# A change to a kernel

A Trainium2 kernel in raw Bass. Each change is traced through the code before it is run; then its result is given, and at the end why.

## The inputs

From the reference program:

~~~python
D_MODEL = 2048
BATCH = 1
SEQ = 256
DEPTH = 1
HEAD_DIM = 128
N_MIX_HEADS = D_MODEL // HEAD_DIM
A_HEADS = N_MIX_HEADS // 4
B_HEADS = (N_MIX_HEADS - A_HEADS) // 2
C_HEADS = N_MIX_HEADS - A_HEADS - B_HEADS
A_DK = HEAD_DIM
A_DV = HEAD_DIM
A_W = A_HEADS * A_DK
B_W = B_HEADS * HEAD_DIM
C_W = C_HEADS * HEAD_DIM
MIX_W = A_W + B_W + C_W
IN_SPLITS = [A_W, A_W, A_W, A_W, B_W, B_W, B_W, B_HEADS, C_W, C_W, C_W]
IN_COLS = sum(IN_SPLITS)
A_CHUNK = 64
B_Q_BLOCK = 128
C_BLOCK = 256
C_TOPK = 3
C_Q_BLOCK = 64
D_FF = 5632
CONV_W = 3
PLE_DIM = 256
EPS = 1e-6
TINY = 1e-30
NEG = -1e30
MIX_WIDTH = D_MODEL
BLOCK = 128
SWA_HEADS = 16
SWA_KV_HEADS = 2
SWA_HEAD_DIM = 64
SWA_GROUP = SWA_HEADS // SWA_KV_HEADS
WINDOW = 128
REL_BUCKETS = 32
REL_MAX_DIST = 128
MLA_HEADS = 8
MLA_Q_RANK = 384
MLA_KV_RANK = 128
MLA_NOPE_DIM = 128
MLA_ROPE_DIM = 64
MLA_V_DIM = 128
MLA_QK_DIM = MLA_NOPE_DIM + MLA_ROPE_DIM
ROPE_THETA = 10000.0
D_FF_2 = 4 * D_MODEL
OFF_SWA_Q = 0
def setup_inputs(seed=0):
    out = dict(first_inputs(seed))
    for name, value in second_inputs(seed + 1).items():
        if name != "x":
            out[name + "_2"] = value
    return out
def setup_inputs(seed=0):
    import zlib
    import numpy as np
    out = dict(_drawn_inputs(seed))
    spreads = {}
    factors = {'attn_norm': 3.946,
     'fox_bf': 4.395,
     'hgrn_onorm': 8.0,
     'fox_qnorm': 8.0,
     'fox_knorm': 8.0,
     'moba_qnorm': 8.0,
     'moba_knorm': 8.0,
     'ffn_norm': 4.233,
     'conv_b': 8.0,
     'ple_norm': 64.0,
     'b_mod_2': 5.096,
     'attn_norm_g_2': 8.0,
     'swa_sinks_2': 200.0,
     'rel_bias_2': 12.301,
     'mla_q_norm_g_2': 31.587,
     'mla_kv_norm_g_2': 38.469,
     'mlp_norm_g_2': 22.836,
     'final_norm_g_2': 21.845}
    for name, (base, spread) in spreads.items():
        noise = np.random.default_rng([zlib.crc32(name.encode()), seed]).standard_normal(out[name].shape)
        drawn = base * np.exp(spread * noise) if base else spread * noise
        out[name] = __import__('jax').numpy.asarray(drawn.astype(out[name].dtype))
    for name, factor in factors.items():
        out[name] = (out[name] * factor).astype(out[name].dtype)
    return out
~~~

## The kernel

This version passes the check below. Parts that the changes do not touch are left out, as marked.

~~~python
from contextlib import ExitStack
import numpy as np
import concourse.bass as bass
from concourse import mybir
F32 = mybir.dt.float32
F32R = mybir.dt.float32r
ACT = mybir.ActivationFunctionType
ALU = mybir.AluOpType
AX = mybir.AxisListType
P = 128
T = 256
DM = 2048
KB = DM // P
# ... lines 14 to 18 left out
D_FF = 5632
D_FF2 = 8192
SWA_H, SWA_D, SWA_KV = 16, 64, 2
MLA_H, MLA_N, MLA_R = 8, 128, 64
MLA_QR, MLA_KVR = 384, 128
REL = 32
# ... lines 25 to 40 stand in the diff
LOOK = 3
NMOD = 2 * 6 * KB
MOD_SLOTS = 2
COLS = {}
# ... lines 45 to 51 stand in the diff
def stages(*names):
    return {n: i + 1 for i, n in enumerate(names)}
class Counts:
    def __init__(self, eng, **start):
        self.eng, self.n, self.i, self.per = eng, dict(start), None, {}
    def val(self, name, value):
        step = self.per.get(name, 0)
        return value + self.i * step if step else value
    def loop(self, times, body, **per):
        before = dict(self.n)
        with self.eng.Fori(0, times) as i:
            self.i, self.per = i, per
            body()
        up = {k: self.n[k] - before[k] for k in self.n}
        assert all(up[k] == per.get(k, 0) for k in up), (up, per)
        self.i, self.per = None, {}
        for k in up:
            self.n[k] = before[k] + times * up[k]
# ... lines 70 to 74 left out
def build(nc, a):
    ctx = ExitStack()
    with ctx:
        base = [16512]
        def at(name, shape, off_kb, dt=F32):
            return nc.alloc_sbuf_tensor_at(name, shape, dt, offset=base[0] + int(off_kb * 1024))
# ... lines 81 to 88 left out
        x = at("x", [P, KB, T], 80)
        xs = at("xs", [P, KB, 2, T], 96, F32R)
        mix = at("mix", [P, KB, T], 128)
        sec = at("sec", [P, 37, T], 144)
        S0, S1 = 0, 19
        ident = at("ident", [P, P], 181)
        ones = at("ones", [P, P], 181.5)
        dist = at("dist", [P, T], 182)
# ... lines 97 to 103 stand in the diff
        gsc = at("gsc", [P, 2], 187.375)
        sil = at("sil", [P, 2048], 144)
        T0 = 187.5
# ... lines 107 to 127 left out
        perm = at("perm", [P, P], T0 + 19)
        rtmp = at("rtmp", [P, 2, T], T0 + 3)
        relb = at("relb", [REL + 1, SWA_H], T0)
# ... lines 131 to 143 stand in the diff
        s_round, s_split, s_used, s_evac = map(sem, ("hi_rounded", "lo_ready", "half_used", "block_taken"))
        s_modl = [sem(f"mod_loaded{i}") for i in range(MOD_SLOTS)]
        s_modu, s_mod = sem("mod_used"), sem("mod_ready")
        s_dch, s_ach = sem("dve_chain"), sem("act_chain")
# ... lines 148 to 162 left out
        s_conv, s_gel, s_hy, s_hh, s_h = map(sem, ("conv_ready", "gelu_ready", "h_ready", "h_hi_ready", "h_pair_ready"))
        s_ps, s_pled = map(sem, ("ple_sigmoid", "ple_added"))
        s_fin, s_out = map(sem, ("final_ready", "out_stored"))
        block = ctx.enter_context(nc.Block())
        cols = lambda name: par[:, COLS[name][0]:COLS[name][0] + COLS[name][1]]
        col = lambda name, k=0: par[:, COLS[name][0] + k:COLS[name][0] + k + 1]
# ... lines 169 to 177 stand in the diff
        FIRST["end"] = (u0, b0)
        assert u0 == UNITS
        J_FOX, J_MOBA, J_SWA, J_MLA = 0, 2 * B_H, 2 * (B_H + C_H), 2 * (B_H + C_H + SWA_H)
# ... lines 181 to 183 left out
        n = 0
        for name, k in (("attn", 16), ("mix", 16), ("ffn", 16), ("p", 2), ("ple", 16), ("attn2", 16),
                        ("cq", 4), ("mix2", 16), ("mlp2", 16)):
            XS[name] = n
            n += k
        DONE = {"out": FIRST["ffn1"][1], "ffn1": FIRST["plep"][1], "out2": FIRST["ffn2"][1], "ffn2": FIRST["end"][1]}
        H0 = CH * NC1
        HN_FOX, HN_MOBA, HN_MLA = 0, 6, 12
        def gemm_blocks(kind, h):
            if kind == "full":
                return [(0, [(t, 8 * h + t) for t in range(8)], h == 0, h == 1)]
            if kind == "eight":
                return [(h, [(t, t) for t in range(8)], True, True)]
            if kind == "quad":
# ... lines 198 to 203 left out
        NBLK = {"full": 1, "eight": 2, "quad": 4, "uq": 4, "oct": 8, "one": 8}
        GAIN_XS = {N_ATTN: "attn", N_FFN: "ffn", N_PLE: "ple", N_ATTN2: "attn2", N_MLP2: "mlp2"}
# ... lines 206 to 211 left out
        assert MOBA_N + 7 <= 2 * U_C and MOBA_J + 2 * C_H + JOB_LAG <= 2 * U_OUT
# ... lines 213 to 215 left out
        def share(n, i, first, end):
            i, m = i - first, end - first
# ... lines 218 to 263 left out
        def _(sp):
            sp.dma_start(x[:, :, :], a["x"]).then_inc(s_x, 16)
            for dst, src in ((par[:, :], a["par"]), (ident[:, :], a["ident"]),
                             (dist[:, :], a["dist"]), (causal[:, :], a["causal"])):
                sp.dma_start(dst, src).then_inc(s_par, 16)
# ... lines 269 to 287 left out
        def _(pool):
# ... lines 289 to 291 left out
            with pool.Fori(0, NMOD // MOD_SLOTS - 1) as i:
                for n in range(MOD_SLOTS):
                    pool.wait_ge(s_modu, i * MOD_SLOTS + n + 1)
# ... lines 295 to 301 left out
            for g in range(4):
# ... lines 303 to 305 left out
                for h in range(4):
                    src = bass.AP(tensor=rel_dram.tensor, offset=g * P * 1536 + h * 384 + P - 1,
                                  ap=[[1536 - 1, P], [1, T]])
                    pool.dma_start(tbias[:, 4 * g + h, :], src).then_inc(s_rb, 16)
# ... lines 310 to 312 left out
        def _(pe):
            c = Counts(pe, h=0, b=0, hp=0)
            def unit(kind, src, xwait=None, between=None):
                for half in range(2):
                    if between:
                        between(half)
                    hh, b = c.n["h"], c.n["b"]
                    pe.wait_ge(s_split, c.val("h", hh + 1))
                    hi, lo = wh[:, hh % HS, :], wl[:, hh % HS, :]
                    for bi, tiles, first, last in gemm_blocks(kind, half):
                        if first and b + bi >= 4:
                            pe.wait_ge(s_evac, c.val("b", b + bi - 3))
                        out = PS[(b + bi) % 4]
                        for n, (t, k) in enumerate(tiles):
                            if xwait is not None and (half == 0 or kind == "full"):
                                pe.wait_ge(s_xs, xwait + k + 1)
                            w = slice(t * P, (t + 1) * P)
                            s, e = first and n == 0, last and n == len(tiles) - 1
                            pair = src[:, k, :, :].rearrange("p a t -> p (a t)")
                            if e and not s:
                                nc.tensor.matmul(out[:, 0:T], lo[:, w], src[:, k, 0, :], start=False, stop=False)
                                m = nc.tensor.matmul(out[:, :], hi[:, w], pair, start=False, stop=True)
                            else:
                                nc.tensor.matmul(out[:, :], hi[:, w], pair, start=s, stop=e)
                                m = nc.tensor.matmul(out[:, 0:T], lo[:, w], src[:, k, 0, :], start=False,
                                                     stop=e, skip_group_check=e)
                    m.then_inc(s_used, 1)
                    c.n["h"] += 1
                c.n["b"] += NBLK[kind]
            def fulls(n, name):
                unit("full", xs, XS[name])
                for j in range(1, n - (n - 1) // 4 * 4):
                    unit("full", xs)
                c.loop((n - 1) // 4, lambda: [unit("full", xs) for _ in range(4)], h=8, b=4)
# ... lines 347 to 436 left out
            def fox(i):
                head_sums(HN_FOX, i)
                if 0 <= i - FOX_V < B_H // 2:
                    pe.wait_ge(s_evac, FIRST["C"][1])
                    v_transposes(0, sec[:, S0 + 2 * B_H:S0 + 3 * B_H, :], i - FOX_V)
# ... lines 442 to 446 left out
            for u in range(U_C):
                unit("full", xs, between=lambda q: fox(2 * u + q))
            def moba(i):
                if i == 0:
                    pe.wait_ge(s_evac, FIRST["out"][1])
                    pe.wait_ge(s_oe, J_MOBA)
                    for g in range(C_H // 2):
                        v_transposes(3, sec[:, S1 + 2 * C_H:S1 + 3 * C_H, :], g)
# ... lines 455 to 457 left out
            def eights(name, between):
                for u in range(U_OUT):
                    unit("eight", xs[:, 0:8, :, :], XS[name] if u == 0 else None, lambda q: between(2 * u + q))
                unit("eight", xs[:, 8:16, :, :], XS[name] + 8)
                for u in range(1, U_OUT):
                    unit("eight", xs[:, 8:16, :, :])
            eights("mix", moba)
            norm(N_FFN)
# ... lines 466 to 480 stand in the diff
            fulls(U_PLEG, "ple")
            norm(N_ATTN2)
            def swa(i):
# ... lines 484 to 493 left out
                if i == LAT:
# ... lines 495 to 501 left out
                    for t in range(2):
                        m = nc.tensor.transpose(PS[7][:, qt(t)], sec[:, SWA_V, qt(t)], ident[:, :])
# ... lines 504 to 511 left out
            for u in range(U_IN2):
                unit("full", xs, XS["attn2"] if u == 0 else None, lambda q: swa(2 * u + q))
            for u in range(U_UQ):
                unit("uq", xs, XS["cq"] if u == 0 else None, lambda q: swa(2 * (U_IN2 + u) + q))
            pe.wait_ge(s_xs, XS["cq"] + 4)
            for u in range(U_UKV):
                unit("one", xs[:, 3:4, :, :], between=lambda q: swa(2 * (U_IN2 + U_UQ + u) + q))
            def mla(i):
                if i == 0:
                    pe.wait_ge(s_cs, 32)
                    pe.wait_ge(s_evac, FIRST["out2"][1])
                    pe.wait_ge(s_oe, J_MLA)
                if i < len(ROPE):
                    if i >= 2:
                        pe.wait_ge(s_kvr, i - 1)
                    nc.tensor.matmul(PS[4 + i % 2][:, 0:T], perm[:, :], sec[:, ROPE[i], :],
# ... lines 528 to 530 left out
                for j in mla_steps(i):
                    if j == 0:
                        pe.wait_ge(s_kvr, len(ROPE))
# ... lines 534 to 542 stand in the diff
            norm(N_FINAL)
        @block.scalar
        def _(act):
            c = Counts(act, h=0, g=0, y=0)
            def rnd(h):
                if h < 2 * UNITS:
# ... lines 549 to 552 left out
                    if h >= HS:
                        act.wait_ge(s_used, c.val("h", h - HS + 1))
                    nc.scalar.activation(wh[:, h % HS, :], raw[:, u % RAW, (h % 2) * 1024:(h % 2 + 1) * 1024],
                                         ACT.Copy).then_inc(s_round, 1)
            def step(after=None, between=None):
                for q in range(2):
                    rnd(c.n["h"] + LOOK)
                    c.n["h"] += 1
                    if after and q == 0:
                        after()
                    if between:
                        between(q)
            def steps(n):
                for _ in range(n):
                    step()
            def norm(n, name=None):
                if n:
                    act.wait_ge(s_evac, DONE[name]) if name in DONE else act.wait_ge(s_pled, KB)
# ... lines 571 to 576 left out
                if n != N_FINAL:
                    for k in range(KB):
                        act.wait_ge(s_yn, KB * n + k + 1)
# ... lines 580 to 670 left out
            def fox(i):
# ... lines 672 to 677 left out
                if i == FOX_V + 1:
                    act.wait_ge(s_fv, 1)
                    nc.scalar.activation(gtmp[:, :], sec[0:B_H, S0 + 18, :], ACT.Abs).then_inc(s_fa, 1)
# ... lines 681 to 690 left out
                head_norm(HN_MOBA, S1, i - MOBA_N)
            for u in range(U_C):
                step(between=lambda q: fox(2 * u + q))
# ... lines 694 to 699 left out
            def eights(phase, first_done, jobs_done, between):
                act.wait_ge(s_oe, first_done)
                his(phase, [mix[:, k, :] for k in range(8)])
                for u in range(U_OUT):
                    step(between=lambda q: between(2 * u + q))
                act.wait_ge(s_oe, jobs_done)
                his(phase, [mix[:, k, :] for k in range(8, KB)], 8)
                c.loop(U_OUT // 4, lambda: steps(4), h=8)
            eights("out", J_MOBA, J_SWA, moba)
            act.wait_ge(s_xs, XS["mix"] + 16)
            act.dma_start(mix[:, 0:2, :], a["p"]).then_inc(s_p, 16)
            norm(N_FFN, "out")
# ... lines 712 to 736 stand in the diff
            act.wait_ge(s_used, 2 * FIRST["pleg"][0])
            norm(N_PLE, "ffn1")
            def sigmoid(j):
                act.wait_ge(s_evac, FIRST["pleg"][1] + j + 1)
                nc.scalar.activation(yf[:, j % 2, :], yf[:, j % 2, :], ACT.Sigmoid).then_inc(s_ps, 1)
            for j in range(U_PLEG):
                step((lambda: sigmoid(j - 1)) if j else None)
            sigmoid(U_PLEG - 1)
            norm(N_ATTN2)
            def swa(i):
# ... lines 747 to 754 left out
                if i == LAT:
                    act.wait_ge(s_evac, FIRST["in2"][1] + CKV + 1)
                    nc.scalar.activation(hsq4[:, :, :], sec[:, CQ:CQ + 4, :], ACT.Square).then_inc(s_hsq, 1)
# ... lines 758 to 768 left out
            for u in range(U_IN2):
                step(between=lambda q: swa(2 * u + q))
            his("uq", [sec[:, CQ + k, :] for k in range(4)])
            for u in range(U_IN2, U_IN2 + U_UQ + U_UKV):
                step(between=lambda q: swa(2 * u + q))
# ... lines 774 to 776 left out
                for j in mla_steps(i):
                    job_step(J_MLA, mla_job, 2 * MLA_H, j)
# ... lines 779 to 789 stand in the diff
            c = Counts(dve, h=0, b=0, c=0, m=0, g=0, y=0, l=0)
            def link(*ins):
                for i in ins:
                    i.then_inc(s_dch, 1)
                c.n["c"] += len(ins)
                dve.wait_ge(s_dch, c.val("c", c.n["c"]))
            def sub(h):
                if h < 2 * UNITS:
                    dve.wait_ge(s_round, c.val("h", h + 1))
                    nc.vector.tensor_tensor(wl[:, h % HS, :], raw[:, (h // 2) % RAW, (h % 2) * 1024:(h % 2 + 1) * 1024],
                                            wh[:, h % HS, :].bitcast(F32), ALU.subtract).then_inc(s_split, 1)
            def half(before=None, after=None):
                if before:
                    dve.wait_ge(s_used, c.val("h", c.n["h"]))
                    before()
                sub(c.n["h"] + LOOK)
                if after:
                    after()
                c.n["h"] += 1
            def tail(before):
                dve.wait_ge(s_used, c.val("h", c.n["h"]))
                before()
# ... lines 812 to 814 left out
            def take(dst):
                nc.vector.tensor_reduce(dst, bank()[:, :].rearrange("p (a t) -> p t a", a=2), AX.X, ALU.add
                                        ).then_inc(s_evac, 1)
            def add_blocks(ks, gate=None):
                bs = [bank() for _ in ks]
                for q in range(2):
                    ins = []
                    for k, b in zip(ks, bs):
                        if gate is None:
                            ins.append(nc.vector.tensor_tensor(x[:, k, :], b[:, q * T:(q + 1) * T], x[:, k, :], ALU.add))
                        else:
                            ins.append(nc.vector.scalar_tensor_tensor(x[:, k, :], b[:, q * T:(q + 1) * T],
                                                                      gate[:, k:k + 1], x[:, k, :], ALU.mult, ALU.add))
                    if q == 0:
                        link(*ins)
                    else:
                        for i in ins:
                            i.then_inc(s_evac, 1)
            def mods(n, where=None):
                dst = modp if where is None else modt
                for j in range(n):
                    m = c.n["m"]
                    v = 16 * (m // 2 + 1)
                    dve.wait_ge(s_modl[m % 2], v + c.i * (8 * c.per["m"]) if c.per else v)
                    o = m if where is None else where + j
                    nc.vector.tensor_tensor_reduce(out=modraw[:, m % 2, :], in0=modraw[:, m % 2, :],
                                                   in1=cb[:, (m % 2) * 1024:(m % 2 + 1) * 1024],
# ... lines 842 to 848 stand in the diff
                tail(lambda: ev(n - 1))
            def eights(name, jobs_done, between, gate=None, nmod=0):
                for part in range(2):
# ... lines 852 to 855 left out
                    for i in range(2 * U_OUT):
                        half((lambda: add_blocks([i - 1], gate)) if i else None,
                             after=lambda: (mods(nmod * (i % 2)) if part else between(i)))
                    tail(lambda: add_blocks([KB - 1], gate))
            def lo(x0, k, src):
                dve.wait_ge(s_yh, x0 + k + 1)
                nc.vector.tensor_tensor(xs[:, k, 1, :], src, xs[:, k, 0, :].bitcast(F32), ALU.subtract).then_inc(s_xs, 1)
            def inv_var(dst, src, n):
                link(nc.vector.tensor_scalar(dst, src, 1.0 / n, EPS, ALU.mult, ALU.add))
                return nc.vector.reciprocal(dst, dst)
            def norm(n, gain, shift=None):
# ... lines 867 to 869 left out
                for k in range(KB + 2):
                    if k < KB and n == N_FINAL:
                        nc.vector.scalar_tensor_tensor(mix[:, k, :], x[:, k, :], gain[:, k:k + 1], rstd[:, :],
                                                       ALU.mult, ALU.mult).then_inc(s_fin, 1)
                    elif k < KB:
# ... lines 875 to 918 left out
                        m = nc.vector.tensor_scalar(small[:, 4 * q:4 * q + 1], top, d["sink"], -1.0, ALU.max, ALU.mult)
# ... lines 920 to 970 left out
            def hgrn(i):
# ... lines 972 to 990 left out
                if i == 5:
                    dve.wait_ge(s_ha, HA["ln"])
                    nc.vector.tensor_tensor(f4, f4, kq[:, :, :], ALU.add).then_inc(s_hv, 1)
# ... lines 994 to 1022 left out
                if i == LV0 + 3 * len(LEVELS) + 2:
                    dve.wait_ge(s_hp, HP["var"])
                    link(*[nc.vector.tensor_scalar(kkf[:, 512 * g:512 * (g + 1)], PS[4 + g][:, :], 1.0 / HD, EPS,
                                                   ALU.mult, ALU.add) for g in range(2)])
                    nc.vector.reciprocal(kkf, kkf).then_inc(s_hv, 1)
                if i == LV0 + 3 * len(LEVELS) + 3:
                    dve.wait_ge(s_ha, HA["rstd"])
                    link(*[nc.vector.scalar_tensor_tensor(mixf[:, 512 * g:512 * (g + 1)], PS[6 + g][:, :], cols("onorm"),
# ... lines 1031 to 1033 left out
            fulls(U_B, lambda j: take(sec[:, S0 + j, :]), between=hgrn)
            link(nc.vector.tensor_scalar(gsc[:, 0:1], cols("fq"), HD ** -0.5, None, ALU.mult),
                 nc.vector.tensor_scalar(gsc[:, 1:2], cols("mq"), HD ** -0.5, None, ALU.mult))
            z = sec[0:B_H, S0 + 18, :]
            def fox(i):
                head_norm(HN_FOX, S0, gsc[:, 0:1], cols("fk"), i)
                if i == FOX_V:
                    nc.vector.tensor_scalar(z, z, cols("bf")[0:B_H, :], None, ALU.add).then_inc(s_fv, 1)
                if i == FOX_V + 2:
                    dve.wait_ge(s_fa, 2)
                    link(nc.vector.tensor_scalar(z, z, 0.0, None, ALU.min))
                    nc.vector.tensor_scalar(gtmp[:, :], gtmp[:, :], 1.0, None, ALU.add).then_inc(s_fv, 1)
                if i == FOX_V + 4:
                    dve.wait_ge(s_fa, 3)
                    link(nc.vector.tensor_tensor(z, z, gtmp[:, :], ALU.subtract))
                    link(nc.vector.tensor_tensor_scan(fnp[:, 0, qt(0)], ones[0:B_H, :], z[:, qt(0)], 0.0, ALU.mult, ALU.add))
                    link(nc.vector.tensor_tensor_scan(fnp[:, 0, qt(1)], ones[0:B_H, :], z[:, qt(1)], fnp[:, 0, P - 1:P],
                                                      ALU.mult, ALU.add))
                    nc.vector.tensor_scalar(fnp[:, 1, :], fnp[:, 0, :], -1.0, None, ALU.mult).then_inc(s_qk, 1)
# ... lines 1053 to 1059 stand in the diff
            dve.wait_ge(s_oe, J_MOBA)
# ... lines 1061 to 1076 stand in the diff
                if y >= 2:
                    dve.wait_ge(s_hy, c.val("y", y - 1))
                take(up[:, j % 2, :])
                dve.wait_ge(s_evac, c.val("b", c.n["b"]))
                dve.wait_ge(s_gel, c.val("y", y + 1))
                if y >= 2:
                    dve.wait_ge(s_h, c.val("y", y - 1))
                nc.vector.tensor_tensor(yf[:, y % 2, :], up[:, j % 2, :], gel[:, j, :], ALU.mult).then_inc(s_hy, 1)
                c.n["y"] += 1
            def h_lo(buf, j):
                l = c.n["l"]
                dve.wait_ge(s_hh, c.val("l", l + 1))
                nc.vector.tensor_tensor(hs[:, buf, j, 1, :], yf[:, l % 2, :], hs[:, buf, j, 0, :].bitcast(F32),
                                        ALU.subtract).then_inc(s_h, 1)
                c.n["l"] += 1
            def units(n, ev, first=None, lo_first=None, h_lo_of=None, nmod=0, m0=None):
# ... lines 1093 to 1126 stand in the diff
                for hf in range(2):
                    o = 8 * u + 4 * hf
                    half((lambda: [take(mix[:, o - 4 + q, :]) for q in range(4)]) if o else None)
            tail(lambda: [take(mix[:, 12 + q, :]) for q in range(4)])
            norm(N_PLE, cols("ple"))
            def ple_in(j):
                take(yf[:, j % 2, :])
            def ple_add(j):
                dve.wait_ge(s_ps, j + 1)
                link(nc.vector.tensor_tensor(up[:, 1, :], yf[:, j % 2, :], mix[:, j, :], ALU.mult))
                nc.vector.tensor_tensor(x[:, j, :], x[:, j, :], up[:, 1, :], ALU.add).then_inc(s_pled, 1)
            rest = NMOD - c.n["m"]
            for j in range(U_PLEG):
                half((lambda: ple_in(j - 1)) if j else None, after=lambda: mods(rest * (j + 1) // U_PLEG - rest * j // U_PLEG))
                half(after=(lambda: ple_add(j - 1)) if j else None)
            tail(lambda: ple_in(U_PLEG - 1))
            ple_add(U_PLEG - 1)
            parts = modp[:, :].rearrange("p (n a) -> p n a", a=2)
            link(nc.vector.tensor_tensor(mod[:, :], parts[:, :, 0], parts[:, :, 1], ALU.add))
            link(nc.vector.tensor_tensor(mod[:, :], mod[:, :], cols("bmod"), ALU.add))
            SH1, SC1, G1, SH2, SC2, G2 = (mod[:, KB * i:KB * (i + 1)] for i in range(6))
            link(nc.vector.tensor_scalar(gmod[:, 0:KB], SC1, 1.0, None, ALU.add),
                 nc.vector.tensor_scalar(gmod[:, KB:2 * KB], SC2, 1.0, None, ALU.add))
            link(nc.vector.tensor_tensor(gmod[:, 0:KB], gmod[:, 0:KB], cols("attn2"), ALU.mult))
            m = nc.vector.tensor_tensor(gmod[:, KB:2 * KB], gmod[:, KB:2 * KB], cols("mlp2"), ALU.mult)
# ... lines 1152 to 1187 left out
            def mla(i):
                if i == 0:
                    dve.wait_ge(s_cs, 32)
                    dve.wait_ge(s_evac, FIRST["out2"][1])
                if i < len(ROPE):
# ... lines 1193 to 1195 left out
                    b = sec[:, ROPE[i], :]
                    m1 = nc.vector.tensor_tensor(rtmp[:, 0, :], PS[4 + i % 2][:, 0:T], cossin[:, 1, :], ALU.mult)
                    link(m1, nc.vector.tensor_tensor(rtmp[:, 1, :], b, cossin[:, 0, :], ALU.mult))
                    nc.vector.tensor_tensor(b, rtmp[:, 0, :], rtmp[:, 1, :], ALU.add).then_inc(s_kvr, 1)
# ... lines 1200 to 1205 left out
            norm(N_MLP2, gmod[:, KB:2 * KB], SH2)
            def relu2(j):
                y = c.n["y"]
                dve.wait_ge(s_hy, c.val("y", y - 1))
                take(up[:, j % 2, :])
                dve.wait_ge(s_evac, c.val("b", c.n["b"]))
                dve.wait_ge(s_h, c.val("y", y - 1))
                nc.vector.scalar_tensor_tensor(yf[:, y % 2, :], up[:, j % 2, :], 0.0, up[:, j % 2, :],
                                               ALU.max, ALU.mult).then_inc(s_hy, 1)
                c.n["y"] += 1
            units(CH, relu2, h_lo_of=lambda j: h_lo(0, j))
            units(CH, relu2, first=lambda: relu2(CH - 1), lo_first=lambda: h_lo(0, CH - 1), h_lo_of=lambda j: h_lo(1, j))
            def ffn2_body():
# ... lines 1219 to 1225 stand in the diff
            norm(N_FINAL, cols("final"))
_OUT = "out_0_dram"
def kernel(**inputs):
    import concourse.bacc as bacc
    from concourse.bass_utils import run_bass_kernel_spmd as run
    i = {k: np.asarray(v) for k, v in inputs.items()}
    f32 = np.float32
    def feature_major(m):
        return np.ascontiguousarray(m.T.reshape(-1, P, m.shape[0]).transpose(1, 0, 2))
    def tiles(m):
        k, n = m.shape
        return m.reshape(k // P, P, n // P, P).transpose(2, 1, 0, 3)
    w = np.zeros((UNITS, P, 2, 8, P), f32)
    at = [0]
    def put(t, per_half):
        b, _, k, _ = t.shape
        if per_half == 0:
            w[at[0]:at[0] + b] = t.reshape(b, P, 2, 8, P)
            at[0] += b
        else:
            t = t.reshape(b // (2 * per_half), 2, per_half, P, k, P).transpose(0, 3, 1, 2, 4, 5)
            n = t.shape[0]
            w[at[0]:at[0] + n, :, :, 0:per_half * k] = t.reshape(n, P, 2, per_half * k, P)
            at[0] += n
# ... lines 1250 to 1252 left out
    put(tiles(w_in[:, 0:o]), 0)
    put(tiles(w_in[:, o:o + P]), 0)
    put(tiles(w_in[:, o + B_H:o + B_H + 3 * c_w]), 0)
    for k in (0, KB // 2):
        put(tiles(i["w_out"][0])[:, :, k:k + KB // 2, :], 1)
# ... lines 1258 to 1269 stand in the diff
    q, kv = SWA_H * SWA_D, SWA_D
    kr = q + 2 * SWA_KV * kv + MLA_QR + MLA_KVR
    lat = q + 2 * SWA_KV * kv
    put(tiles(np.concatenate([w2[:, lat:kr], w2[:, kr:], w2[:, kr:]]
                             + [w2[:, q + g * kv:q + (g + 1) * kv] for g in (0, 0, 1, 1)]
                             + [w2[:, q + SWA_KV * kv:lat], w2[:, 0:q]], axis=1)), 0)
    uq = i["w_uq_2"][0].reshape(MLA_QR, MLA_H, MLA_N + MLA_R)
    put(tiles(np.concatenate([uq[:, :, :MLA_N].reshape(MLA_QR, -1), uq[:, :, MLA_N:].reshape(MLA_QR, -1)], axis=1)), 2)
    ukv = i["w_ukv_2"][0].reshape(MLA_KVR, MLA_H, MLA_N + HD)
    put(tiles(np.concatenate([ukv[:, :, :MLA_N].reshape(MLA_KVR, -1), ukv[:, :, MLA_N:].reshape(MLA_KVR, -1)], axis=1)), 4)
    for k in (0, KB // 2):
        put(tiles(i["w_out_2"][0])[:, :, k:k + KB // 2, :], 1)
# ... lines 1282 to 1288 stand in the diff
    par = np.zeros((P, NPAR), f32)
    def param(name, v):
        o, k = COLS[name]
        par[:, o:o + k] = v.reshape(k, P).T
    for name, key in (("attn", "attn_norm"), ("ffn", "ffn_norm"), ("ple", "ple_norm"), ("attn2", "attn_norm_g_2"),
                      ("mlp2", "mlp_norm_g_2"), ("final", "final_norm_g_2"), ("fq", "fox_qnorm"), ("fk", "fox_knorm"),
                      ("mq", "moba_qnorm"), ("mk", "moba_knorm"), ("onorm", "hgrn_onorm"), ("lb", "lb_logits"),
                      ("qn", "mla_q_norm_g_2"), ("kvn", "mla_kv_norm_g_2"), ("bmod", "b_mod_2")):
# ... lines 1297 to 1303 stand in the diff
    dist = np.where(seen, -(P + p_ - j_), -1e33).astype(f32)
    causal = np.where(seen, 0.0, NEG).astype(f32)
    s_, t_ = np.arange(P)[:, None], np.arange(P)[None, :]
    hmask = np.stack([s_ == t_] + [(s_ // (2 * m) == t_ // (2 * m)) & (s_ // m % 2 == 0) & (t_ // m % 2 == 1)
                                   for m in LVL], axis=1).astype(f32)
    d = 2 * P - 1 - np.arange(3 * P)
    ok = (d >= 0) & (d < P)
    nf = np.maximum(d, 1).astype(f32)
    far = REL // 2 + (np.log(nf / f32(REL // 2)) / f32(np.log(P / (REL // 2))) * f32(REL // 2)).astype(np.int32)
    bucket = np.where(ok, np.where(d < REL // 2, d, np.minimum(far, REL - 1)), REL)
    oneh = (np.arange(REL + 1)[:, None] == bucket[None, :]).astype(f32)
    rel = np.concatenate([i["rel_bias_2"], np.full((1, SWA_H), NEG, f32)], axis=0)
    half = MLA_R // 2
    freq = f32(10000.0) ** (-np.arange(half, dtype=f32) / f32(half))
    ang = (np.arange(T, dtype=f32)[None, :] * freq[:, None])[np.arange(P) % half]
    sign = np.where(np.arange(P) % MLA_R < half, -1.0, 1.0).astype(f32)[:, None]
    cossin = np.stack([np.cos(ang), sign * np.sin(ang)], axis=1).astype(f32)
    swap = np.where(np.arange(P) % MLA_R < half, np.arange(P) + half, np.arange(P) - half)
    perm = (np.arange(P)[:, None] == swap[None, :]).astype(f32)
    arrays = {
        "w": w.reshape(UNITS, P, 2048),
        "wmod": np.ascontiguousarray(i["w_mod_2"][0].T).reshape(6 * KB, P, 2, 1024).transpose(0, 2, 1, 3).reshape(NMOD, P, 1024),
        "x": feature_major(i["x"][0]), "p": feature_major(i["p"][0, 0]),
        "c": np.ascontiguousarray(np.broadcast_to(i["c_2"], (P, DM))),
        "par": par, "ident": np.eye(P, dtype=f32), "dist": dist, "causal": causal, "hmask": hmask,
# ... lines 1329 to 1340 left out
~~~

## The check

Each version is built for the chip and then run in the instruction-level simulator with its race detector on. The run must end, and the outputs must be finite and agree with the reference within bounds. A version can fail by a data race, a semaphore race, a deadlock, NaN or inf, wrong values, a read of memory that it has not written, or a refusal by the build. The simulator fills memory that was never written with NaN and refuses most reads of bytes that still belong to an earlier tile.

## Change 1, to the kernel above

~~~diff
--- before.py
+++ after.py
@@ -25,16 +25,17 @@
 LVL = [1, 2, 4, 8, 16, 32, 64]
 LN_SPLIT = 2.0 ** -40
 SLOPES = [float(np.float32(2.0) ** np.float32(-8.0 * (i + 1) / C_H)) for i in range(C_H)]
-CH = 4
+CH = 8
 NC1 = D_FF // (CH * P)
+CH_LAST = D_FF // P - CH * NC1
 NC2 = D_FF2 // (CH * P)
 U_A, U_B, U_C = 16, 19, 18
 U_OUT = 8
-U_FFN1 = NC1 * 12
+U_FFN1 = 3 * D_FF // P
 U_PLEP, U_PLEG = 2, 16
 U_IN2 = 16
 U_UQ, U_UKV = 3, 2
-U_FFN2 = NC2 * 8
+U_FFN2 = 2 * D_FF2 // P
 UNITS = U_A + U_B + U_C + 2 * U_OUT + U_FFN1 + U_PLEP + U_PLEG + U_IN2 + U_UQ + U_UKV + 2 * U_OUT + U_FFN2
 RAW = 4
 HS = 4
@@ -45,7 +46,7 @@
 _n = 0
 for _name, _k in (("attn", 16), ("ffn", 16), ("ple", 16), ("attn2", 16), ("mlp2", 16), ("final", 16),
                   ("fq", 1), ("fk", 1), ("mq", 1), ("mk", 1), ("onorm", 1), ("lb", 4),
-                  ("qn", 3), ("kvn", 1), ("bf", 1), ("sink", 16), ("bmod", 96), ("conv", 16 * NC1)):
+                  ("qn", 3), ("kvn", 1), ("bf", 1), ("sink", 16), ("bmod", 96), ("conv", 4 * (D_FF // P))):
     COLS[_name] = (_n, _k)
     _n += _k
 NPAR = _n
@@ -97,7 +98,7 @@
         causal = at("causal", [P, T], 183)
         par = at("par", [P, NPAR], 184)
         mod = at("mod", [P, 6 * KB], 185.75)
-        modt = at("modt", [P, 32], 186.125)
+        modt = at("modt", [P, 3 * CH], 186.125)
         modp = at("modp", [P, NMOD], 186.25)
         gmod = at("gmod", [P, 2 * KB], 187)
         small = at("small", [P, 64], 187.125)
@@ -131,13 +132,13 @@
         relh = at("relh", [REL + 1, SWA_H, P], T0 + 0.5)
         oneh = at("oneh", [REL + 1, 384], T0 + 8.5)
         rrow = at("rrow", [P, 4, 384], T0 + 10)
-        hg = at("hg", [P, CH, T + 2], 144)
-        cv = at("cv", [P, 4, T], 148.25)
-        gel = at("gel", [P, CH, T], 152.25)
-        up = at("up", [P, 2, T], 156.25)
-        yf = at("yf", [P, 2, T], 158.25)
-        cvp = at("cvp", [P, 16], 160.25)
-        hs = at("hs", [P, 2, CH, 2, T], 161, F32R)
+        up = at("up", [P, 2, T], 144)
+        yf = at("yf", [P, 2, T], 146)
+        hs = at("hs", [P, 2, CH, 2, T], 148, F32R)
+        hg = at("hg", [P, 2, T + 2], 164)
+        cv = at("cv", [P, 2, T], 166.25)
+        gel = at("gel", [P, CH, T], 168.25)
+        cvp = at("cvp", [P, 4 * CH], 176.25)
         PS = [ctx.enter_context(nc.psum_tensor(f"ps{i}", [P, 512], F32)) for i in range(8)]
         rel_dram = nc.dram_tensor("rel_rows", [4, P, 4, 384], F32, kind="Internal").ap()
         s_raw = [sem(f"raw_loaded{i}") for i in range(RAW)]
@@ -169,9 +170,9 @@
         FIRST = {}
         u0 = b0 = 0
         for name, nu, nb in (("A", U_A, 16), ("B", U_B, 19), ("C", U_C, 18), ("out", U_OUT, 16), ("outb", U_OUT, 16),
-                             ("ffn1", U_FFN1, NC1 * 24), ("plep", U_PLEP, 16), ("pleg", U_PLEG, 16),
+                             ("ffn1", U_FFN1, 2 * (D_FF // P) + KB * (NC1 + 1)), ("plep", U_PLEP, 16), ("pleg", U_PLEG, 16),
                              ("in2", U_IN2, 16), ("uq", U_UQ, 12), ("ukv", U_UKV, 16),
-                             ("out2", U_OUT, 16), ("out2b", U_OUT, 16), ("ffn2", U_FFN2, NC2 * 20)):
+                             ("out2", U_OUT, 16), ("out2b", U_OUT, 16), ("ffn2", U_FFN2, NC2 * (CH + KB))):
             FIRST[name] = (u0, b0)
             u0 += nu
             b0 += nb
@@ -466,15 +467,21 @@
             def down(buf):
                 c.n["hp"] += CH
                 pe.wait_ge(s_h, c.val("hp", c.n["hp"]))
-                for _ in range(4):
-                    unit("quad", hs[:, buf, :, :, :])
-            def ups(name=None):
-                for j in range(CH):
+                for _ in range(KB // 2):
+                    unit("eight", hs[:, buf, :, :, :])
+            def ups(n=CH, name=None):
+                for j in range(n):
                     unit("full", xs, XS[name] if name and j == 0 else None)
-            ups("ffn")
+            ups(name="ffn")
             ups()
-            c.loop(NC1 - 1, lambda: (ups(), down(0), ups()), h=24, b=24, hp=CH)
+            c.loop(NC1 - 1, lambda: (ups(), down(0), ups()), h=6 * CH, b=2 * CH + KB, hp=CH)
+            ups(CH_LAST)
             down(0)
+            ups(CH_LAST)
+            pe.wait_ge(s_h, CH * NC1 + CH_LAST)
+            c.n["hp"] += CH_LAST
+            for _ in range(KB // 4):
+                unit("quad", hs[:, 0, 0:CH_LAST, :, :])
             for j in range(U_PLEP):
                 unit("oct", xs, XS["p"] if j == 0 else None)
             norm(N_PLE)
@@ -534,9 +541,9 @@
                     job_step(J_MLA, mla_job, 2 * MLA_H, j)
             eights("mix2", mla)
             norm(N_MLP2)
-            ups("mlp2")
+            ups(name="mlp2")
             ups()
-            c.loop(NC2 // 2 - 1, lambda: (down(0), ups(), down(1), ups()), h=32, b=40, hp=2 * CH)
+            c.loop(NC2 // 2 - 1, lambda: (down(0), ups(), down(1), ups()), h=8 * CH, b=2 * (CH + KB), hp=2 * CH)
             down(0)
             down(1)
             assert c.n["h"] == 2 * UNITS and c.n["b"] == FIRST["end"][1]
@@ -712,25 +719,28 @@
             def gelu(j):
                 c.n["g"] += 1
                 act.wait_ge(s_conv, c.val("g", c.n["g"]))
-                nc.scalar.activation(gel[:, j, :], cv[:, j, :], ACT.Gelu_apprx_tanh).then_inc(s_gel, 1)
+                nc.scalar.activation(gel[:, j, :], cv[:, j % 2, :], ACT.Gelu_apprx_tanh).then_inc(s_gel, 1)
             def h_hi(buf, j):
                 c.n["y"] += 1
                 act.wait_ge(s_hy, c.val("y", c.n["y"]))
                 nc.scalar.activation(hs[:, buf, j, 0, :], yf[:, (c.n["y"] - 1) % 2, :], ACT.Copy).then_inc(s_hh, 1)
-            def gates(first=None):
-                for j in range(CH):
+            def gates(n=CH, first=None):
+                for j in range(n):
                     step((lambda: gelu(j - 1)) if j else first)
-            def ups(buf, first=None):
-                for j in range(CH):
+            def ups(buf, n=CH, first=None):
+                for j in range(n):
                     step((lambda: h_hi(buf, j - 1)) if j else first)
-            def downs(first):
+            def downs(first, n=KB // 2):
                 step(first)
-                steps(3)
+                steps(n - 1)
             gates()
-            ups(0, lambda: gelu(CH - 1))
-            c.loop(NC1 - 1, lambda: (gates(lambda: h_hi(0, CH - 1)), downs(lambda: gelu(CH - 1)), ups(0)),
-                   h=24, g=CH, y=CH)
-            downs(lambda: h_hi(0, CH - 1))
+            ups(0, first=lambda: gelu(CH - 1))
+            c.loop(NC1 - 1, lambda: (gates(first=lambda: h_hi(0, CH - 1)), downs(lambda: gelu(CH - 1)), ups(0)),
+                   h=6 * CH, g=CH, y=CH)
+            gates(CH_LAST, lambda: h_hi(0, CH - 1))
+            downs(lambda: gelu(CH_LAST - 1))
+            ups(0, CH_LAST)
+            downs(lambda: h_hi(0, CH_LAST - 1), KB // 4)
             act.wait_ge(s_p, 16)
             his("plep", [mix[:, k, :] for k in range(2)])
             steps(U_PLEP)
@@ -779,11 +789,11 @@
             eights("out2", J_MLA, J_END, mla)
             norm(N_MLP2, "out2")
             ups(0)
-            ups(1, lambda: h_hi(0, CH - 1))
+            ups(1, first=lambda: h_hi(0, CH - 1))
             c.loop(NC2 // 2 - 1, lambda: (downs(lambda: h_hi(1, CH - 1)), ups(0), downs(lambda: h_hi(0, CH - 1)), ups(1)),
-                   h=32, y=2 * CH)
+                   h=8 * CH, y=2 * CH)
             downs(lambda: h_hi(1, CH - 1))
-            steps(4)
+            steps(KB // 2)
             norm(N_FINAL, "ffn2")
         @block.vector
         def _(dve):
@@ -842,7 +852,7 @@
                                                    scale=1.0, scalar=0.0, op0=ALU.mult, op1=ALU.add,
                                                    accum_out=dst[:, o:o + 1]).then_inc(s_modu, 1)
                     c.n["m"] += 1
-            def fulls(n, ev, nmod=lambda j: 0, between=lambda i: None, last=True):
+            def fulls(n, ev, nmod=lambda j: 0, between=lambda i: None):
                 for j in range(n):
                     half((lambda: ev(j - 1)) if j else None, after=lambda: between(2 * j))
                     half(after=lambda: (between(2 * j + 1), mods(nmod(j))))
@@ -1053,7 +1063,7 @@
                 if 0 <= i - FOX_J < 2 * B_H + JOB_LAG:
                     job_step(J_FOX, fox_job, 2 * B_H, i - FOX_J)
                 head_norm(HN_MOBA, S1, gsc[:, 1:2], cols("mk"), i - MOBA_N)
-            fulls(U_C, lambda j: take(sec[:, S1 + j, :]), between=fox)
+            fulls(U_C, lambda j: take(sec[:, S1 + j, :]), lambda j: 1, fox)
             def moba(i):
                 if i >= MOBA_J:
                     job_step(J_MOBA, moba_job, 2 * C_H, i - MOBA_J)
@@ -1061,16 +1071,17 @@
             eights("mix", J_SWA, moba, nmod=1)
             norm(N_FFN, cols("ffn"))
             def conv(j):
-                if c.n["g"] >= CH:
-                    dve.wait_ge(s_conv, c.val("g", c.n["g"] - CH + 1))
-                take(hg[:, j, 2:T + 2])
+                q = j % 2
+                if c.n["g"] >= 2:
+                    dve.wait_ge(s_conv, c.val("g", c.n["g"] - 1))
+                take(hg[:, q, 2:T + 2])
                 w = lambda i: cvp[:, 4 * j + i:4 * j + i + 1]
                 dve.wait_ge(s_evac, c.val("b", c.n["b"]))
-                if c.n["g"] >= CH:
-                    dve.wait_ge(s_gel, c.val("g", c.n["g"] - CH + 1))
-                link(nc.vector.tensor_scalar(cv[:, j, :], hg[:, j, 2:T + 2], w(2), w(3), ALU.mult, ALU.add))
-                link(nc.vector.scalar_tensor_tensor(cv[:, j, :], hg[:, j, 1:T + 1], w(1), cv[:, j, :], ALU.mult, ALU.add))
-                nc.vector.scalar_tensor_tensor(cv[:, j, :], hg[:, j, 0:T], w(0), cv[:, j, :], ALU.mult, ALU.add).then_inc(s_conv, 1)
+                if c.n["g"] >= 2:
+                    dve.wait_ge(s_gel, c.val("g", c.n["g"] - 1))
+                link(nc.vector.tensor_scalar(cv[:, q, :], hg[:, q, 2:T + 2], w(2), w(3), ALU.mult, ALU.add))
+                link(nc.vector.scalar_tensor_tensor(cv[:, q, :], hg[:, q, 1:T + 1], w(1), cv[:, q, :], ALU.mult, ALU.add))
+                nc.vector.scalar_tensor_tensor(cv[:, q, :], hg[:, q, 0:T], w(0), cv[:, q, :], ALU.mult, ALU.add).then_inc(s_conv, 1)
                 c.n["g"] += 1
             def product(j):
                 y = c.n["y"]
@@ -1093,34 +1104,39 @@
                 for j in range(n):
                     half((lambda: ev(j - 1)) if j else first,
                          after=(lambda: h_lo_of(j - 1)) if j and h_lo_of else (lo_first if j == 0 else None))
-                    half(after=(lambda: mods(nmod, m0 + j * nmod)) if nmod else None)
+                    half(after=(lambda: mods(nmod, m0 if m0 is None else m0 + j * nmod)) if nmod else None)
             def downs(first, lo_first=None, gate=None, nmod=0, m0=None):
-                for j in range(4):
-                    half((lambda: add_blocks([4 * j - 2, 4 * j - 1], gate)) if j else first,
-                         after=lo_first if j == 0 else None)
-                    half(lambda: add_blocks([4 * j, 4 * j + 1], gate),
-                         after=(lambda: mods(nmod, m0 + j * nmod)) if nmod else None)
+                for i in range(KB):
+                    half((lambda: add_blocks([i - 1], gate)) if i else first,
+                         after=lo_first if i == 0 else
+                         ((lambda: mods(nmod, m0 + (i // 2) * nmod)) if nmod and i % 2 else None))
             def last_down(gate=None):
-                return lambda: add_blocks([14, 15], gate)
-            def load_taps(n, dyn=False):
-                o = COLS["conv"][0] + 16 * n
-                src = par[:, bass.ds(c.i * 16 + o, 16)] if dyn else par[:, o:o + 16]
-                link(nc.vector.tensor_copy(cvp[:, :], src))
+                return lambda: add_blocks([KB - 1], gate)
+            def load_taps(n, blocks=CH, dyn=False):
+                o = COLS["conv"][0] + 4 * CH * n
+                src = par[:, bass.ds(c.i * (4 * CH) + o, 4 * CH)] if dyn else par[:, o:o + 4 * blocks]
+                link(nc.vector.tensor_copy(cvp[:, 0:4 * blocks], src))
             link(nc.vector.memset(hg[:, :, 0:2], 0.0))
             load_taps(0)
-            units(CH, conv)
-            units(CH, product, first=lambda: conv(CH - 1), h_lo_of=lambda j: h_lo(0, j))
+            units(CH, conv, nmod=1)
+            units(CH, product, first=lambda: conv(CH - 1), h_lo_of=lambda j: h_lo(0, j), nmod=1)
             def ffn1_body():
-                units(CH, conv, first=lambda: product(CH - 1), lo_first=lambda: (h_lo(0, CH - 1), load_taps(1, True)),
+                units(CH, conv, first=lambda: product(CH - 1), lo_first=lambda: (h_lo(0, CH - 1), load_taps(1, dyn=True)),
                       nmod=1, m0=0)
                 downs(lambda: conv(CH - 1), nmod=1, m0=CH)
-                units(CH, product, first=last_down(), h_lo_of=lambda j: h_lo(0, j), nmod=MODS_UP, m0=2 * CH)
-                link(nc.vector.tensor_copy(modp[:, bass.ds(c.i * MODS1 + M0, MODS1)], modt[:, 0:MODS1]))
-            M0 = c.n["m"]
-            MODS_UP, MODS1 = 0, 8
-            c.loop(NC1 - 1, ffn1_body, h=24, b=24, c=2 * 8 + 2 * CH + 2, m=MODS1, g=CH, y=CH, l=CH)
-            downs(lambda: product(CH - 1), lo_first=lambda: h_lo(0, CH - 1))
-            tail(last_down())
+                units(CH, product, first=last_down(), h_lo_of=lambda j: h_lo(0, j), nmod=1, m0=2 * CH)
+                link(nc.vector.tensor_copy(modp[:, bass.ds(c.i * MODS + M0, MODS)], modt[:, 0:MODS]))
+            MODS, M0 = 3 * CH, c.n["m"]
+            c.loop(NC1 - 1, ffn1_body, h=6 * CH, b=2 * CH + KB, c=KB + 2 * CH + 2, m=MODS, g=CH, y=CH, l=CH)
+            units(CH_LAST, conv, first=lambda: product(CH - 1),
+                  lo_first=lambda: (h_lo(0, CH - 1), load_taps(NC1, CH_LAST)))
+            downs(lambda: conv(CH_LAST - 1))
+            units(CH_LAST, product, first=last_down(), h_lo_of=lambda j: h_lo(0, j))
+            for j in range(KB // 4):
+                half((lambda: add_blocks([4 * j - 2, 4 * j - 1])) if j else (lambda: product(CH_LAST - 1)),
+                     after=None if j else (lambda: h_lo(0, CH_LAST - 1)))
+                half(lambda: add_blocks([4 * j, 4 * j + 1]))
+            tail(lambda: add_blocks([KB - 2, KB - 1]))
             for k in range(2):
                 lo(XS["p"], k, mix[:, k, :])
             for u in range(U_PLEP):
@@ -1219,7 +1235,7 @@
                 for q in range(2):
                     downs(lambda: relu2(CH - 1), lo_first=lambda: h_lo(1 - q, CH - 1), gate=G2)
                     units(CH, relu2, first=last_down(G2), h_lo_of=lambda j: h_lo(q, j))
-            c.loop(NC2 // 2 - 1, ffn2_body, h=32, b=40, c=2 * 2 * 8, y=2 * CH, l=2 * CH)
+            c.loop(NC2 // 2 - 1, ffn2_body, h=8 * CH, b=2 * (CH + KB), c=2 * KB, y=2 * CH, l=2 * CH)
             downs(lambda: relu2(CH - 1), lo_first=lambda: h_lo(1, CH - 1), gate=G2)
             downs(last_down(G2), gate=G2)
             tail(last_down(G2))
@@ -1258,12 +1274,11 @@
     gate, up, down = (i[k][0] for k in ("w_gate", "w_up", "w_down"))
     n = CH * P
     for c in range(NC1 + 1):
-        if c < NC1:
-            put(tiles(gate[:, c * n:(c + 1) * n]), 0)
+        put(tiles(gate[:, c * n:(c + 1) * n]), 0)
         if c:
-            put(tiles(down[(c - 1) * n:c * n, :]), 2)
-        if c < NC1:
-            put(tiles(up[:, c * n:(c + 1) * n]), 0)
+            put(tiles(down[(c - 1) * n:c * n, :]), 1)
+        put(tiles(up[:, c * n:(c + 1) * n]), 0)
+    put(tiles(down[NC1 * n:, :]), 2)
     put(tiles(i["w_ple_proj"][0]), 4)
     put(tiles(i["w_ple_gate"][0]), 0)
     w2 = i["w_in_2"][0]
@@ -1282,7 +1297,7 @@
     ff1, ff2 = i["w_ff1_2"][0], i["w_ff2_2"][0]
     for c in range(NC2 + 2):
         if c >= 2:
-            put(tiles(ff2[(c - 2) * n:(c - 1) * n, :]), 2)
+            put(tiles(ff2[(c - 2) * n:(c - 1) * n, :]), 1)
         if c < NC2:
             put(tiles(ff1[:, c * n:(c + 1) * n]), 0)
     assert at[0] == UNITS
@@ -1297,7 +1312,7 @@
         param(name, i[key])
     par[0:B_H, COLS["bf"][0]] = i["fox_bf"][0]
     par[:, COLS["sink"][0]:COLS["sink"][0] + SWA_H] = i["swa_sinks_2"]
-    taps = np.concatenate([i["conv_w"][0], i["conv_b"]], axis=0).reshape(4, NC1 * CH, P)
+    taps = np.concatenate([i["conv_w"][0], i["conv_b"]], axis=0).reshape(4, -1, P)
     par[:, COLS["conv"][0]:] = taps.transpose(2, 1, 0).reshape(P, -1)
     p_, j_ = np.arange(P)[:, None], np.arange(T)[None, :]
     seen = j_ <= P + p_
~~~

### Trace

1. Hunks, in order.
   - Constants: CH 4→8, NC1 = 5632//1024 = 5, CH_LAST = 44−40 = 4, NC2 = 8, U_FFN1 = 132, U_FFN2 = 128.
   - COLS "conv" = 176 columns; `modt` becomes 24 wide.
   - `up`, `yf`, `hs`, `hg`, `cv`, `gel`, `cvp` are moved; `hg` and `cv` have two slots.
   - FIRST block counts for ffn1 and ffn2.
   - PE: `down` uses "eight"; a short last chunk is added, with loop steps h, b, hp.
   - ACT: `gelu` reads `cv[:, j % 2]`; `gates`, `ups` and `downs` take a length.
   - DVE: `fulls` signature, one mod per unit in U_C, `conv` with two slots, one-block `downs`, `load_taps`, mods in every phase of `ffn1_body`, and a 24-column copy from `modt` to `modp`.
   - Host: packing of down and ff2, and the taps.

2. Does the new layout fit? `modt` at 186.125 KB takes 96 bytes of the 128 before `modp`. `up` is 144–146 and `yf` 146–148. `hs` is 2·8·2·256·4 = 32768 bytes, 148–180, below `ident` at 181. `hg` (2064 bytes) starts at 164, `cv` at 166.25, `gel` runs 168.25–176.25, and `cvp` ends at 176.375. These four lie inside `hs` buffer 1 (164–180). Does ffn1 touch buffer 1? It calls `down(0)`, `h_hi(0, ...)`, `h_lo(0, ...)` and the last four units on `hs[:, 0, 0:CH_LAST]`, so only buffer 0 (148–164). Buffer 1 is written in ffn2, when the gate path is finished.

3. Do units and blocks add up? Gates are 5·8+4 = 44, ups 44, downs 5·8+4 = 44, giving 132. Blocks are 88 + 5·16 + 4·4 = 184, and FIRST has 88 + 16·6 = 184. A loop trip has h = 16+16+16 = 48 and b = 8+16+8 = 32. Both are multiples of 4, and 24 units is a multiple of RAW, so slots repeat. ffn2: a trip is 2·(16+16) = 64 halves and 2·(16+8) = 48 blocks, as passed.

4. Does host order match PE order? c=0 packs gate0, up0; c=1..4 pack gate, down(c−1), up; c=5 packs a 4-block gate, down4, a 4-block up; then the 512-row down with `put(..., 2)`. PE issues ups, ups, four trips of (ups, down, ups), ups(4), down, ups(4), four "quad" units. `put(..., 1)` lays eight k tiles per half, which "eight" reads as (t, t). These agree.

5. Is `conv` safe with two slots? At g=8, j=0, q=0: the wait on `s_conv` is 7, so conv 6, the last reader of that `hg` slot, is complete; `s_gel` ≥ 7 means gelu 6 has read `cv` slot 0. At g=9 `s_gel` ≥ 8 needs gelu 7, which ACT issues in the first step of `downs` or `ups`; conv 9 is in the next gates, so no cycle. Parity of g and j agree since CH is even. The zero columns of both `hg` slots are written by the memset, which is linked.

6. Taps: `load_taps(1, dyn=True)` reads conv + 32 + 32i, i=0..3, chunks 1 to 4. The last reads 160..175, inside 176. Prior readers of `cvp` are done: `product(CH - 1)` waited for the gelu behind the last conv.

7. Does `hs` buffer 0 get overwritten under PE? `h_hi` waits for `s_hy` from a product, which follows a take of an up block issued after `down(0)`. The Trainium skill's TensorE page says matmuls complete in program order, so the down has finished. PE waits for `s_h` at 8(i+1) in the loop, then 40, then 44, matching 44 `h_lo`.

8. Loop count c: sixteen `add_blocks` links, 2·8 conv links, one taps link and one copy link: 34, and the constant is 16+16+2 = 34. m: 8+8+8 = 24 = MODS. In `mods`, the wait grows by 8·24 = 192 per trip, equal to 12 loads per slot times 16. Columns are 0–7, 8–15 (i odd, m0 + i//2) and 16–23, within `modt`.

9. Mods in U_C: `fulls(U_C, ..., lambda j: 1, fox)` binds nmod and between correctly. They write `modp` directly. The declarations of `modraw` and `cb` are left out, so nothing is concluded about them. Printed mods up to the end of the loop are 18+8+16+96 = 138, leaving room in 192 for any in A, which is not shown.

10. Who orders the copy `modp[:, ds(...)] <- modt[:, 0:MODS]` behind the writers of `modt`? The last lines of a trip are `units(CH, product, ..., nmod=1, m0=2 * CH)` and then the copy inside `link`. In `units` at j=7 the second half is `half(after=mods(1, 23))`: no `before`, then `sub`, then `mods`. `mods` waits on `s_modl` and issues `tensor_tensor_reduce` with `accum_out=modt[:, 23:24]` and `.then_inc(s_modu, 1)`. It makes no `link`, and DVE does not wait on `s_modu`. The copy is the next DVE instruction. `link` waits only after its own instruction has been issued.

11. Could an earlier wait cover it? Every wait on DVE up to that point precedes the reduce; `s_modl` concerns the DMA load, so it says nothing about the accumulator write. The Trainium skill's VectorE page states that the DRAIN does not make a same-engine read after write safe without a semaphore. In the code before, `MODS_UP` was 0, so the product units had no mod; the last `modt` write was in `downs`, followed by eight product units with `s_evac` waits. That separation is gone: trip 0 reads column 23 while its write is ordered by nothing.

12. Is the next trip's write to `modt[:, 0]` also exposed? No, the copy's `link` is waited for first. Column 23 alone is open, on all four trips.

13. Weighing: counts, slots, layout and packing close, and no cycle appears. The unguarded read of `modt[:, 23]` right behind its accumulator write occurs in the first ffn1 trip on every schedule. The forecast is a report from the race detector there, before any output is compared.

Verdict before the run: it fails with a data race (chance of passing: 6 in 100).

### Result

The version failed with a data race.

~~~text
RaceCondition: Single-core race (core 0)
READ(modt_65) without proper synchronization with prior op WRITE(modt_65) which is DVE instruction #1009, but this READ is only synchronized with DVE instructions through #1005.
Prior Instruction I-15037 : DVE TENSOR_TENSOR_REDUCE wait:S[mod_loaded1]>=R[DVE_tmp_15011] out=[dt.float32@modraw_52_set+1024:[[2048, 128], [1, 1024]], dt.float32@modt_65_set+23:[[24, 128], [1, 1]]] in=[dt.float32@modraw_52_set+1024:[[2048, 128], [1, 1024]], dt.float32@cb_53_set+1024:[[2048, 128], [1, 1024]], 0, 1] isa_opcode=174 verify=True op_name=TENSOR_TENSOR_REDUCE rd1_en=True subdim=0 shape=CustomDveShape.TTSS imm2=0.0 row=1 perf_max=0 stateful=False 
Current Instruction I-15038 : DVE TensorCopy out=[dt.float32@modp_66_set:R[DVE_tmp_15045][[192, 128], [1, 24]]] in=[dt.float32@modt_65_set:[[24, 128], [1, 24]]]  update:S[dve_chain]++1
~~~

## Trying a fix

Steps 10 and 11 found it: I-15037, DVE #1009, writes `modt` column 23; I-15038 copies all 24 columns, synchronized only through #1005. The repair must wait, before the copy, for the `s_modu` count of every mod so far, which covers column 23.

~~~diff
--- before.py
+++ after.py
@@ -1126,4 +1126,5 @@
                 downs(lambda: conv(CH - 1), nmod=1, m0=CH)
                 units(CH, product, first=last_down(), h_lo_of=lambda j: h_lo(0, j), nmod=1, m0=2 * CH)
+                dve.wait_ge(s_modu, c.val("m", c.n["m"]))
                 link(nc.vector.tensor_copy(modp[:, bass.ds(c.i * MODS + M0, MODS)], modt[:, 0:MODS]))
             MODS, M0 = 3 * CH, c.n["m"]
~~~

Each reduce adds one to `s_modu`. At the copy the printed count is M0 + 24, and `c.val` adds 24 per trip, so the wait covers exactly the mods issued so far. They are all ahead of it on DVE, so no cycle arises, and the `c` count stays 34. The remaining risk is a hidden fault in the later ffn1 or ffn2 phases, or a mod total from the left-out phase A beyond 54; both look unlikely. Chance of passing: 86 in 100.

The patched version passed the check.

The run confirms the cure under the check's race detector; the patched version was not run on a chip. The added wait puts the last reduce before the copy, and the earlier reduces that it also counts stand ahead of that one on the same queue, so no order beyond the need is added. No mod, tile or phase of the change is given up. The printed lines show no second place to mend. The doubt about phase A did not come true.

## Why change 1 failed

The Trainium skill's VectorE page gives the deciding rule: program order and the DRAIN do not make a same-engine read after write safe. By that page a chip may copy a stale last column of `modt` into `modp`; this exact pair was not run on a chip.

Before the change, `MODS_UP` was 0, so four product units and their `s_evac` waits stood between the last `modt` write and the copy.

The trace in hindsight. The forecast of the trace was right, and for the real cause: steps 10 and 11 decided it. Step 12's "Column 23 alone is open" also holds, since the previous mod lies before the last product unit's first half, whose `s_evac` wait covers it.

Step 6 is false in "The last reads 160..175" for the dynamic loads: with i=3 the offset is 32 + 96 = 128, so columns 128 to 159 are read; 160 to 175 belong to `load_taps(NC1, CH_LAST)`. Step 11 is false in "followed by eight product units": `CH` was 4 there, so four.

Step 9 left the `modraw` and `cb` declarations open as unprinted; the patched version's pass settles that doubt for the check.

To carry over. When a change moves or adds work that signals only its own semaphore, such as a reduce with `accum_out`, to just before a read of its output on the same Vector queue, check that a wait on that semaphore or on a later compute instruction of that queue, direct or through another engine, or an explicit drain, comes before the read; a wait issued after the read, as in `link`, does not protect it.
